# A change to a kernel

A Trainium2 kernel in raw Bass. Each change is traced through the code before it is run; then its result is given, and at the end why.

## The inputs

From the reference program:

~~~python
D_MODEL = 1024
BATCH = 1
SEQ = 256
DEPTH = 2
CTX_LEN = 256
GRID_W = 64
EPS = 1e-6
MLA_HEADS = 4
MLA_Q_RANK = 256
MLA_KV_RANK = 128
MLA_NOPE = 64
MLA_ROPE = 32
MLA_V = 64
ROPE_BASE = 10000.0
Q_BLOCK = 128
NA_HEADS = 4
NA_DIM = 64
NA_KR = 8
NA_KC = 16
ML_HEADS = 4
ML_QK = 64
ML_V = 128
ML_CHUNK = 128
N_EXPERTS = 16
D_EXPERT = 1024
EC_FACTOR = 2
MLA_W = MLA_HEADS * MLA_V
NA_W = NA_HEADS * NA_DIM
ML_W = ML_HEADS * ML_V
IN_SIZES = (MLA_Q_RANK, MLA_KV_RANK, MLA_ROPE,
            NA_W, NA_W, NA_W,
            ML_HEADS * ML_QK, ML_HEADS * ML_QK, ML_W, ML_W, 4 * ML_HEADS,
            3 * D_MODEL)
D_IN = sum(IN_SIZES)
kernel_name = 'hybrid_mla_natten_mlstm_ecmoe_diffusion'
_drawn_inputs = setup_inputs
def setup_inputs(seed: int = 0) -> dict:
    key = jax.random.key(seed)
    ks = iter(jax.random.split(key, 32))
    nrm = lambda shape, scale: jax.random.normal(next(ks), shape, jnp.float32) * scale
    L, D = DEPTH, D_MODEL
    f_bias = jnp.linspace(3.0, 6.0, ML_HEADS)
    gate_base = jnp.concatenate([jnp.zeros(ML_HEADS), f_bias, jnp.zeros(ML_HEADS), f_bias])
    return {
        'x': nrm((BATCH, SEQ, D), 1.0),
        'c': nrm((BATCH, D), 1.0),
        'ctx': nrm((BATCH, CTX_LEN, D), 1.0),
        'c_ctx': nrm((D,), 1.0),
        'w_mod': nrm((L, D, 6 * D), 0.5 * D ** -0.5),
        'b_mod': nrm((L, 6 * D), 0.02),
        'g_pre1': 1.0 + nrm((L, D), 0.02),
        'g_post1': 1.0 + nrm((L, D), 0.02),
        'g_pre2': 1.0 + nrm((L, D), 0.02),
        'g_post2': 1.0 + nrm((L, D), 0.02),
        'w_in': nrm((L, D, D_IN), D ** -0.5),
        'g_q': 1.0 + nrm((L, MLA_Q_RANK), 0.02),
        'g_kv': 1.0 + nrm((L, MLA_KV_RANK), 0.02),
        'w_uq': nrm((L, MLA_Q_RANK, MLA_HEADS, MLA_NOPE + MLA_ROPE), MLA_Q_RANK ** -0.5),
        'w_ukv': nrm((L, MLA_KV_RANK, MLA_HEADS, MLA_NOPE + MLA_V), MLA_KV_RANK ** -0.5),
        'rpb': nrm((L, NA_HEADS, 2 * NA_KR - 1, 2 * NA_KC - 1), 0.1),
        'b_ml_gates': gate_base + nrm((L, 4 * ML_HEADS), 0.1),
        'g_ml': 1.0 + nrm((L, ML_W), 0.02),
        'w_br_mla': nrm((L, MLA_W, D), MLA_W ** -0.5),
        'w_br_na': nrm((L, NA_W, D), NA_W ** -0.5),
        'w_br_ml': nrm((L, ML_W, D), ML_W ** -0.5),
        'w_out': nrm((L, D, D), D ** -0.5),
        'w_router': nrm((L, D, N_EXPERTS), D ** -0.5),
        'w_e1': nrm((L, N_EXPERTS, D, D_EXPERT), D ** -0.5),
        'w_e3': nrm((L, N_EXPERTS, D, D_EXPERT), D ** -0.5),
        'w_e2': nrm((L, N_EXPERTS, D_EXPERT, D), D_EXPERT ** -0.5),
    }
def setup_inputs(seed=0):
    import zlib
    import numpy as np
    out = dict(_drawn_inputs(seed))
    spreads = {}
    factors = {'g_post2': 3.091, 'g_q': 7.716, 'g_kv': 2.715, 'rpb': 5.281}
    for name, (base, spread) in spreads.items():
        noise = np.random.default_rng([zlib.crc32(name.encode()), seed]).standard_normal(out[name].shape)
        drawn = base * np.exp(spread * noise) if base else spread * noise
        out[name] = jnp.asarray(drawn.astype(out[name].dtype))
    for name, factor in factors.items():
        out[name] = (out[name] * factor).astype(out[name].dtype)
    return out
~~~

## The kernel

This version passes the check below. Parts that the changes do not touch are left out, as marked.

~~~python
from contextlib import ExitStack
import numpy as np
import concourse.bass as bass
from concourse import mybir
F32 = mybir.dt.float32
ALU = mybir.AluOpType
ACT = mybir.ActivationFunctionType
AX = mybir.AxisListType
P = 128
D = 1024
KD = D // P
CTX = 256
SEQ = 256
T = CTX + SEQ
EPS = 1e-6
NEG = -1e30
GRID_W = 64
HEADS = 4
Q_RANK = 256
NOPE = 64
ROPE = 32
QK = NOPE + ROPE
NA_KR, NA_KC = 8, 16
RPB_R, RPB_C = 2 * NA_KR - 1, 2 * NA_KC - 1
ML_V = 128
N_EXP = 16
CAP = 32
GROUP = P // CAP
SLOTS = 8
SLOT = 2048
BLK = SLOT // KD
# ... lines 32 to 34 left out
def rope_table():
# ... lines 36 to 38 left out
    inv = (np.float32(10000.0) ** (-np.arange(nf, dtype=np.float32) / np.float32(nf))).astype(np.float32)
    ang = (pos[:, None, :] * inv[None, :, None]).astype(np.float32)
    cos = np.repeat(np.cos(ang)[:, None], 2, 1).reshape(ROPE, SEQ)
    sin = np.stack([-np.sin(ang), np.sin(ang)], 1).reshape(ROPE, SEQ)
    return np.stack([cos, sin], 1).astype(np.float32)
class Layer:
    def __init__(self, n):
# ... lines 46 to 49 left out
        self.tq = slice(self.t0, T)
        self.nt = len(self.chunks)
        self.ns = len(self.streams)
        self.units = [(kind, 2 * hp + i, t) for kind in ("mla", "na") for hp in range(HEADS // 2) for t in self.chunks
                      for i in range(2)]
        self.pairs = [(h, d) for h in range(HEADS) for d in range(2)]
        self.M = CAP * self.ns
        self.NT = P // self.M
        self.NW = D // self.NT
UNITS0, PAIRS0 = 32, 8
LAYER0 = dict(
    params_mg=16, params=64, wgp_ready=1, wuqr_ready=1, v_ones=1, rel_loaded=16 * 2 * HEADS, rel_mm=1, rel_turned=1, rel_ready=1,
# ... lines 62 to 68 stand in the diff
    x_post1=4, x_post2=4, logit_parts=4, lgT_ready=4, logits=4, logits_used=4, lg_shift=1, lg_exp=1, aff_ready=1, affT_tr=1, rank_ready=1, rank_tr=1,
    hot_ready=16, rows_scaled=16, weighted=4, gathered=16, gt_tr=4, gt_ready=4, xs_lat=8, xs_ctx=8, silu=N_EXP,
    hid_ready=N_EXP, hid_tr=N_EXP, hidT_ready=N_EXP, y_taken=N_EXP,
    scattered=32, ya_added=33,
)
def before(name, l):
    return LAYER0[name] * l
# ... lines 76 to 94 left out
            loads += [("mod", *MOD_GROUPS[o], k) for o, k in mods_first(layer, step)]
        if 1 <= jp < KD // 2 - 1:
            loads += [("branch", layer, jp + 1)]
    loads += [("out", layer, nb) for nb in range(D // BLK)]
    return loads
def ring_loads(layer):
# ... lines 101 to 107 stand in the diff
    turn = 0
    for name in 2 * PROJECTIONS:
        if name[:2] in ("nq", "nk", "nv"):
            b = 7
        elif name[:4] == "gate" and name[4] != "_":
            b = 6 + int(name[4]) % 2
# ... lines 114 to 120 left out
def pj_index(l, name):
    return l * len(PROJECTIONS) + PROJECTIONS.index(name)
# ... lines 123 to 166 left out
def backbone(nc, x, c, ctx, c_ctx, w_mod, b_mod, g_pre1, g_post1, g_pre2, g_post2, w_in, g_q, g_kv, w_uq, w_ukv,
             rpb, b_ml_gates, g_ml, w_br_mla, w_br_na, w_br_ml, w_out, w_router, w_e1, w_e3, w_e2, rope, out):
    with ExitStack() as stack:
# ... lines 170 to 172 left out
        def sem(name):
            if name not in sems:
                sems[name] = stack.enter_context(nc.semaphore(name))
            return sems[name]
# ... lines 177 to 192 left out
        wuq = sb("wuq", 2, HEADS, QK + ROPE)
# ... lines 194 to 198 left out
        vcol = sb("vcol", 32)
# ... lines 200 to 208 left out
        arena = sb("arena", ARENA)
        def view(at, *dims):
            n = int(np.prod(dims))
            assert at + n <= ARENA, (at, dims)
            v = arena[:, at:at + n]
            if len(dims) == 1:
                return v
            names = "abcde"[:len(dims)]
            return v.rearrange(f"p ({' '.join(names)}) -> p {' '.join(names)}",
                               **{k: d for k, d in zip(names, dims)})
        hT = view(0, KD, T)
        mT = view(4096, HEADS, T)
# ... lines 221 to 226 left out
        sgo = view(14352, HEADS, T)
        mv1 = view(10240, 4, HEADS, ML_V + 1)
        hml = view(12304, 4, HEADS, ML_V)
# ... lines 230 to 232 left out
        R3 = view(21008, 3, T)
        gcol = view(22544, 4, 64)
        enm = view(22800, 4, 64)
        xn1 = view(12304, 4, D)
        junk1 = view(19968, D)
        cq = view(10240, 2, T)
# ... lines 239 to 262 stand in the diff
        junk_y = view(12288, D)
        hots, Srs, Sgs = ([view(19968 + 512 * b, 2, 2, P), view(19200 + 256 * b, 1, 2, P)] for b in range(3))
        mod4_acc = [view(at, 512) for at in (13312, 13824, 21504, 22912)]
        XTs = [view(8192, 4, KD, P), view(6144, 4, KD, P)]
        XSTs = [[view(8192 + 2048 * b, KD, GROUP, 64) for b in range(2)],
                [view(8192 + 1024 * b, KD, GROUP, 32) for b in range(2)]]
# ... lines 269 to 276 left out
        affT = view(22144, SEQ)
        lgT = view(22400, T)
        wk = [view(22400 + 256 * b, SEQ) for b in range(2)]
        GT = view(22400, 2, SEQ)
        msk = view(22912, SEQ)
        csum = view(23168, SEQ)
        pmT = view(23424, 2, 32)
        shl = view(23488, 2, N_EXP)
        wuq_flat = wuq.rearrange("p k h e -> p (k h e)")
        wrs = wuq_flat[:, 0:512].rearrange("p (s k e) -> p s k e", s=2, k=KD)
        wsh = wuq_flat[:, 512:768].rearrange("p (s k e) -> p s k e", s=2, k=KD)
        ps = stack.enter_context(nc.psum_tensor("ps", [P, 8, 512], F32))
        COL_C, COL_GQ, COL_GKV, COL_GML = 0, 16, 20, 22
# ... lines 290 to 302 left out
        used = sem("weights_used")
# ... lines 304 to 306 left out
        def _(sp):
            sp.dma_start(vrow[0:8, :], c.rearrange("a (k p) -> (a k) p", p=P)).then_inc(small, 16)
            sp.dma_start(vrow[8:16, :], c_ctx.rearrange("(k p) -> k p", p=P)).then_inc(small, 16)
            sp.dma_start(vrow[16:20, :], g_q.rearrange("l (k p) -> (l k) p", p=P)).then_inc(small, 16)
            sp.dma_start(vrow[20:22, :], g_kv).then_inc(small, 16)
            sp.dma_start(vrow[22:30, :], g_ml.rearrange("l (k p) -> (l k) p", p=P)).then_inc(small, 16)
            sp.dma_start(rope_t[64:96, :, :], rope).then_inc(small, 16)
            for s, src in ((1, x), (0, ctx)):
                sp.dma_start(X[:, 2 * s:2 * s + 2, :], src.rearrange("a (c p) d -> p (a c) d", p=P)).then_inc(sem("x_loaded"), 16)
            def spare_free(l, name):
                if name[:3] == "mix" and name[3:].isdigit():
                    sp.wait_ge(sem("mg_branch"), before("mg_branch", l) + 24)
                    if l == 0:
                        sp.wait_ge(sem("mod_part"), 2 * KD + 4 + int(name[3:]) + 1)
                elif name == "ctx_rows":
                    sp.wait_ge(sem("n1_xn"), before("n1_xn", l) + 4)
                elif name == "mixer_consts":
                    sp.wait_ge(sem("roped"), before("roped", l) + 1)
                    sp.wait_ge(sem("proj_ready"), pj_index(l, "v3") + 1)
                elif name == "old_rows":
# ... lines 327 to 333 stand in the diff
                    sp.wait_ge(sem("x_post1"), before("x_post1", l) + layers[l].nt)
                elif name == "yg":
                    sp.wait_ge(sem("n2_rstd"), before("n2_rstd", l) + layers[l].nt)
                    sp.wait_ge(sem("mod_summed"), 3)
                elif name == "xst1":
                    sp.wait_ge(sem("logit_parts"), before("logit_parts", l) + layers[l].nt)
                else:
                    sp.wait_ge(sem("wo_ready"), before("wo_ready", l) + 4 * layers[l].nt)
            def load(n, dst, src):
                if isinstance(SLOT_OF[n], str):
                    spare_free(0 if n < BASE[1] else 1, SLOT_OF[n])
                elif PREVIOUS[n] is not None:
                    sp.wait_ge(used, PREVIOUS[n] + 1)
                sp.dma_start(dst, src).then_inc(landed(n), 16)
            for l in range(2):
                n_ring, n_expert = BASE[l], BASE[l] + len(ring_loads(l))
                for (kind, lw, *a), j in issue_order(l):
                    if kind == "mod4":
                        sp.wait_ge(sem("mg_branch"), 24)
                        if a[0] >= 4:
                            sp.wait_ge(sem("mod_part"), 2 * KD + a[0] - 3)
                        g = MOD_GROUPS[4][1]
                        sp.dma_start(spare_slots[f"mix{a[0] % 4}"], w_mod[1, a[0] * P:(a[0] + 1) * P, g * SLOT:(g + 1) * SLOT])\
# ... lines 357 to 359 left out
                    if kind == "branch":
                        jp = a[0]
                        if jp < 2:
                            sp.wait_ge(sem("attn_score"), before("attn_score", l) + len(layers[l].units) // 2 + 1)
                        else:
                            sp.wait_ge(sem("mg_branch"), before("mg_branch", l) + 6 * (jp - 1))
                        cols = slice(jp * BLK, (jp + 1) * BLK)
                        for k0, w in ((0, w_br_mla), (2, w_br_na), (4, w_br_ml)):
                            k1 = k0 + w.shape[1] // P
# ... lines 369 to 384 left out
            for s in range(2):
                sp.wait_ge(sem("x_post2"), before("x_post2", 1) + s + 1)
                sp.dma_start(out[0, s * P:(s + 1) * P, :], X[:, 2 + s, :]).then_inc(sem("out_stored"), 16)
            sp.wait_ge(sem("out_stored"), 32)
        @block.gpsimd
        def _(pool):
# ... lines 391 to 400 left out
            def params_mla(l):
                for k in range(2):
                    pool.dma_start(wuq[:, k, :, 0:QK], w_uq[l, k * P:(k + 1) * P, :, :]).then_inc(sem("params"), 16)
# ... lines 404 to 476 left out
            def gates_weights(l):
# ... lines 478 to 481 left out
                for d in range(2):
                    for f in range(2):
                        at = (2 * d + f) * HEADS
                        own(pool.tensor_copy(gate_sum[:, f, d, 0:HEADS], sum4[:, at:at + HEADS]))
                pool.nop().then_inc(sem("wgp_ready"), 1)
            def rope_weights(l):
# ... lines 488 to 492 left out
                pool.nop().then_inc(sem("wuqr_ready"), 1)
# ... lines 494 to 497 left out
            def rel_bias(l):
                pool.wait_ge(sem("sc_ready"), before("sc_ready", l) + HEADS)
                for r in range(2):
                    for h in range(HEADS):
                        at = ((l * HEADS + h) * RPB_R + NA_KR - 1 - 2 - r) * RPB_C + NA_KC - GRID_W
                        src = bass.AP(rpb.tensor, at, [[1, GRID_W], [RPB_C, 6], [1, GRID_W]])
                        pool.dma_start(BT[64 * r:64 * r + 64, h, :, :], src).then_inc(sem("rel_loaded"), 16)
                pool.wait_ge(sem("rel_turned"), before("rel_turned", l) + 1)
                half = NA_KC // 2
# ... lines 507 to 515 left out
            for l in range(2):
                for f in range(2):
                    for d in range(2):
                        p0 = 64 * f + 32 * d
                        at = (2 * d + f) * HEADS
# ... lines 521 to 531 left out
            def router_weights(l):
                pool.wait_ge(sem("router_loaded"), 64 * (l + 1))
                pool.wait_ge(sem("mod_col"), 6 if l else 3)
                pool.wait_ge(sem("proj_ready"), pj_index(l, "q3") + 1)
# ... lines 536 to 543 left out
            for l, L in enumerate(layers):
# ... lines 545 to 552 left out
                for g in range(GROUPS):
# ... lines 554 to 563 left out
                    if g == 0:
                        pool.wait_ge(used, expert_load(l, 1, 1, 3) + 1 if l == 0 else expert_load(l, 0, 2, 3) + 1)
# ... lines 566 to 572 left out
        def _(pe):
            taken = [0]
            def next_slot():
                n = taken[0]
                taken[0] += 1
                pe.wait_ge(landed(n), 16 * USE[n])
                return w_slot(n)
            def transpose(o, i, n):
                return pe.transpose(o, i, ident[0:n, 0:n])
            def mod_product(o, k):
# ... lines 583 to 586 left out
                mm.then_inc(used, 1)
# ... lines 588 to 591 left out
                    pe.wait_ge(sem("mod_part"), KD * (o - 2) + k + 1)
# ... lines 593 to 604 left out
                        pe.wait_ge(sem("mod_part"), KD * (o - 1))
# ... lines 606 to 647 left out
            slot_done = [False]
            def project(l, name, o, pairs, release=False):
                i = pj_index(l, name)
                assert i == pj[0]
                pj[0] += 1
                if BANK_USED_BY[i] is not None:
                    pe.wait_ge(sem("proj_taken"), BANK_USED_BY[i] + 1)
                for k, (a, b) in enumerate(pairs):
                    mm = pe.matmul(o(ps[:, PROJECTION_BANK[i], :]), a, b, start=k == 0, stop=k == len(pairs) - 1)
                    if k == 0 and slot_done[0]:
                        mm.then_inc(used, 1)
                        slot_done[0] = False
                mm.then_inc(sem("proj_ready"), 1)
                slot_done[0] |= release
            def blk(w, n=BLK):
                return w[:, 0:KD * n].rearrange("p (k n) -> p k n", k=KD)
            def feature_major(l, name, w, j, tok, release):
                project(l, name, lambda b: b[:, tok],
                        [(w[:, k, j * P:(j + 1) * P], hT[:, k, tok]) for k in range(KD)], release)
# ... lines 667 to 669 left out
            for l, L in enumerate(layers):
                tq = L.tq
# ... lines 672 to 689 left out
                def parts_of(name, stationary, ready):
# ... lines 691 to 693 left out
                    if BANK_USED_BY[i] is not None:
                        pe.wait_ge(sem("proj_taken"), BANK_USED_BY[i] + 1)
# ... lines 696 to 706 left out
                pe.wait_ge(sem("proj_taken"), pj_index(l, "gate_parts") + 1)
# ... lines 708 to 724 left out
                pe.wait_ge(sem("proj_taken"), pj[0])
# ... lines 726 to 774 left out
                feature_major(l, "ckv", w, 0, slice(0, T), False)
                parts_of("kr_parts", lambda k: w[:, k, P:P + ROPE], False)
                slot_done[0] = True
                w_cq = blk(next_slot())
                for j in range(2):
                    feature_major(l, f"cq{j}", w_cq, j, tq, j == 1)
                i = pj_index(l, "kr")
                assert i == pj[0]
                pj[0] += 1
                pe.wait_ge(sem("proj_taken"), pj_index(l, "kr_parts") + 1)
                pe.wait_ge(sem("proj_taken"), BANK_USED_BY[i] + 1)
                pe.matmul(ps[64:96, PROJECTION_BANK[i], :], sum4[:, :], kr_parts, start=True, stop=True).then_inc(used, 1)
                slot_done[0] = False
                pe.matmul(ps[96:128, PROJECTION_BANK[i], 0:SEQ], sum4_turned[:, :], kr_parts[:, CTX:T], start=True, stop=True)\
                    .then_inc(sem("proj_ready"), 1)
                pe.wait_ge(sem("proj_taken"), pj_index(l, "ckv") + 1)
                project(l, "ckv_sum", lambda b: b[:, :], [(ones[:, :], sq[:, 2, :])])
                pe.wait_ge(sem("proj_taken"), pj_index(l, "cq1") + 1)
                project(l, "cq_sum", lambda b: b[:, tq], [(ones[:, :], sq[:, k, tq]) for k in range(2)])
                pe.wait_ge(sem("rel_loaded"), before("rel_loaded", l) + 2 * HEADS * 16)
                pe.wait_ge(sem("num_used"), before("num_used", l) + len(L.pairs) * L.nt // 2)
                bt = BT.rearrange("p h d c -> p (h d c)")
# ... lines 797 to 829 stand in the diff
                def score(i):
                    kind, h, t = L.units[i]
                    nkey = T if t >= 2 else CTX
                    if i >= 2:
                        pe.wait_ge(sem("attn_exp"), before("attn_exp", l) + i - 1)
                    p0 = 64 * (h % 2)
                    if kind == "mla":
                        a, b = qT[0:QK, h, t * P:(t + 1) * P], kT[0:QK, h, 0:nkey]
# ... lines 838 to 840 left out
                def turn(i):
# ... lines 842 to 846 left out
                    for j in range(nk_):
                        mm = transpose(ps[:, 2 + i % 2, j * P:(j + 1) * P], Pa[i % 2][:, j * P:(j + 1) * P], P)
                    mm.then_inc(sem("attn_tr"), 1)
                def values(i):
                    kind, h, t = L.units[i]
                    nk_ = 4 if t >= 2 else 2
                    v = vM if kind == "mla" else nv
# ... lines 854 to 856 left out
                    for j in range(nk_):
                        for b in range(2):
                            mm = pe.matmul(ps[64 * b:64 * b + 64, 4 + i // 2 % 2, 0:P], v[:, j, (h + b) * 64:(h + b + 1) * 64],
                                           PT[b][:, j * P:(j + 1) * P], start=j == 0, stop=j == nk_ - 1)
                    mm.then_inc(sem("attn_v"), 1)
                def gate_products(n0, n1):
                    for n in range(n0, n1):
                        f, k = divmod(n, KD)
                        g = pj_index(l, f"gate{f}")
                        if n % (2 * KD) == 0:
                            gate_w[0] = blk(next_slot())
                        if k == 0:
                            assert g == pj[0]
                            pj[0] += 1
                            if BANK_USED_BY[g] is not None:
                                pe.wait_ge(sem("proj_taken"), BANK_USED_BY[g] + 1)
                        mm = pe.matmul(ps[:, PROJECTION_BANK[g], tq], gate_w[0][:, k, (f % 2) * P:(f % 2 + 1) * P], hT[:, k, tq],
# ... lines 874 to 882 stand in the diff
                    if i < nu:
                        score(i)
                    if i < nu:
                        gate_products(6 * KD * i // nu, 6 * KD * (i + 1) // nu)
                    if 1 <= i <= nu:
# ... lines 888 to 891 left out
                pe.wait_ge(sem("proj_taken"), pj[0])
                pe.nop().then_inc(used, 1)
                u = 0
                for jp in range(KD // 2):
                    wb = branches[jp % 2]
                    pe.wait_ge(sem(f"branch_landed_{jp % 2}"), 48 * (2 * l + jp // 2 + 1))
                    for m in range(3):
                        if jp:
                            wg = blk(next_slot())
                        for half in range(2):
                            if u >= 3:
                                pe.wait_ge(sem("mg_used"), before("mg_used", l) + u - 2)
                            cols = slice(half * P, (half + 1) * P)
# ... lines 905 to 909 left out
                            k0, src = ((0, aT["mla"]), (2, aT["na"]), (4, mT))[m]
                            nk_ = 4 if m == 2 else 2
                            freed = 0
                            for k in range(nk_):
# ... lines 914 to 917 left out
                                if freed and k == nk_ - 2:
                                    mm.then_inc(used, freed)
                            mm.then_inc(sem("mg_branch"), 1)
# ... lines 921 to 933 left out
                pe.wait_ge(sem("merged"), before("merged", l) + KD)
                wo = [blk(next_slot()) for nb in range(D // BLK)]
                o = 0
                for t in L.chunks:
                    for nb in range(D // BLK):
                        if o >= 6:
                            pe.wait_ge(sem("wo_taken"), before("wo_taken", l) + o - 5)
                        for k in range(KD):
                            mm = pe.matmul(ps[:, o % 6, 0:BLK], merged[:, k, t * P:(t + 1) * P], wo[nb][:, k, :],
                                           start=k == 0, stop=k == KD - 1)
                            if k == 0 and t == L.chunks[-1] and nb:
                                mm.then_inc(used, 1)
# ... lines 946 to 953 left out
                pe.nop().then_inc(used, 1)
# ... lines 955 to 981 left out
                def logit_sums(j):
                    t = L.chunks[j]
                    at = (t % 2 * L.ns + L.streams.index(t // 2)) * N_EXP
# ... lines 985 to 997 left out
                    pe.wait_ge(sem("mod_part"), 3 * KD)
# ... lines 999 to 1041 left out
                def scatter(g):
# ... lines 1043 to 1045 left out
                    for o in range(NB_):
                        si, c2, half = o // 4, (o // 2) % 2, o % 2
# ... lines 1048 to 1051 left out
                def expert_in(e, m):
                    for q in range(4):
# ... lines 1054 to 1069 left out
                        mm.then_inc(used, 1)
# ... lines 1071 to 1075 left out
                def expert_out(e):
# ... lines 1077 to 1079 left out
                    for q in range(4):
# ... lines 1081 to 1087 left out
                        mm.then_inc(used, 1)
                gather(0)
                for e in range(N_EXP + 1):
# ... lines 1091 to 1094 left out
                    g, at = divmod(e, GROUP)
# ... lines 1096 to 1116 left out
        def _(act):
# ... lines 1118 to 1127 left out
            def exp_ln():
                act.preload_act_table_set("natural_log_exp_and_others")
# ... lines 1130 to 1137 left out
            def norm_ctx(l, which, dst):
                n = f"n{which}"
                sc, sh = ((SC1, SH1), (SC2, SH2))[which - 1]
                for k in range(KD):
                    act.wait_ge(sem(f"{n}_tr"), before(f"{n}_tr", l) + k + 1)
                    act.activation(dst[:, k, 0:CTX], ps[:, k % 2, 0:CTX], ACT.Identity, bias=mod_col(l, sh, k, 0),
                                   scale=mod_col(l, sc, k, 0)).then_inc(sem(f"{n}_ctx"), 1)
            pj = [0]
            def bank(l, name):
                i = pj_index(l, name)
                assert i == pj[0]
                pj[0] += 1
                act.wait_ge(sem("proj_ready"), i + 1)
                return ps[:, PROJECTION_BANK[i], :]
            def took(ins):
                ins.then_inc(sem("proj_taken"), 1)
            def took_plain(o, i, func=ACT.Copy, scale=1.0):
                took(act.activation(o, i, func, scale=scale))
# ... lines 1156 to 1164 left out
            for l, L in enumerate(layers):
                tq, nt = L.tq, L.nt
# ... lines 1167 to 1172 left out
                if l == 0:
                    for k in range(KD):
                        act.wait_ge(sem("n1_tr"), k + 1)
                        copy(hT[:, k, 0:CTX], ps[:, k % 2, 0:CTX]).then_inc(sem("raw_ctx"), 1)
# ... lines 1177 to 1225 left out
                for t in L.chunks:
                    for h in range(HEADS):
# ... lines 1228 to 1232 left out
                b = bank(l, "ckv")
                copy(ckv, b)
                took(act.activation(sq[:, 2, :], b, ACT.Square))
                took_plain(kr_parts, bank(l, "kr_parts"))
                for c2 in range(2):
                    b = bank(l, f"cq{c2}")
                    copy(cq[:, c2, tq], b[:, tq])
                    took(act.activation(sq[:, c2, tq], b[:, tq], ACT.Square))
                b = bank(l, "kr")
                copy(kT[64:96, :, 0:CTX], b[64:96, 0:CTX].rearrange("p (a t) -> p a t", a=1).to_broadcast([32, HEADS, CTX]))
                copy(kr_a, b[64:96, CTX:T])
                took(copy(kr_b, b[96:128, 0:SEQ]))
                for j, (name, n_) in ((1, ("ckv_sum", P)), (0, ("cq_sum", Q_RANK))):
                    b = bank(l, name)
# ... lines 1247 to 1267 stand in the diff
                    if i >= 2:
                        act.wait_ge(sem("attn_v"), before("attn_v", l) + i // 2)
                    copy(PT[i % 2][:, 0:n_], ps[:, 2 + i % 2, 0:n_]).then_inc(sem("attn_pt"), 1)
                nu = len(L.units)
                for i in range(nu + 1):
                    if i < nu:
                        n_ = T if L.units[i][2] >= 2 else CTX
# ... lines 1275 to 1277 left out
                        act.activation(Pa[i % 2][:, 0:n_], ps[:, i % 2, 0:n_], ACT.Exp, bias=stat[:, 32 + i % 2:33 + i % 2],
# ... lines 1279 to 1281 left out
                    for f in range(6):
                        if i < nu and gate_step(f, nu) == i:
                            took_plain(early[f][:, tq], bank(l, f"gate{f}")[:, tq])
                act.wait_ge(sem("attn_o"), before("attn_o", l) + nu // 2)
                act.wait_ge(sem("proj_taken"), pj[0])
                for u in range(24):
# ... lines 1288 to 1292 left out
                    act.activation(sg_m[u % 3][:, tq], src[:, tq], ACT.Sigmoid).then_inc(sem("mg_sig"), 1)
# ... lines 1294 to 1296 left out
                def gate_rows_taken(which, G):
                    for si, s in enumerate(L.streams):
                        for half in range(2):
                            act.wait_ge(sem(f"g{which}_ready"), before(f"g{which}_ready", l) + 2 * si + half + 1)
                            copy(G[:, s, 512 * half:512 * half + 512], ps[:, gate_bank(which, 2 * si + half), :]).then_inc(sem(f"g{which}_taken"), 1)
# ... lines 1302 to 1370 left out
                for e in range(N_EXP + 1):
                    if e < N_EXP:
                        act.wait_ge(used, expert_load(l, e, 0, 3) + 1)
# ... lines 1374 to 1379 left out
                    g, at = divmod(e, GROUP)
# ... lines 1381 to 1397 left out
        def _(dve):
# ... lines 1399 to 1403 left out
            def mod_row(o):
# ... lines 1405 to 1408 left out
                else:
                    dve.wait_ge(used, mod_loaded(o))
                dve.wait_ge(sem("mod_rows_ready"), o + 1)
                own(dve.tensor_tensor(dst, ps[:, 6, :], b_row[:, :], ALU.add))
                dve.scalar_tensor_tensor(out=dst, in0=dst, scalar=one_add[:, g:g + 1], in1=g_row[:, :],
                                         op0=ALU.add, op1=ALU.mult).then_inc(sem("mod_row"), 1)
# ... lines 1415 to 1419 left out
                    dve.wait_ge(sem("mod_part"), done_)
# ... lines 1421 to 1428 left out
                ins.then_inc(sem("mod_part"), 1)
# ... lines 1430 to 1433 left out
                dve.wait_ge(sem("mod_part"), 2 * KD + k)
# ... lines 1435 to 1441 left out
                ins.then_inc(sem("mod_part"), 1)
            def norm_rows(l, which, j, t, dst):
# ... lines 1444 to 1448 left out
                dve.tensor_scalar(a, b, stat[:, t:t + 1], None, ALU.mult).then_inc(sem(f"{n}_xn"), 1)
            def norm_lat(l, which, hdst):
                n = f"n{which}"
                sc, sh = ((SC1, SH1), (SC2, SH2))[which - 1]
                for k in range(KD):
                    dve.wait_ge(sem(f"{n}_tr"), before(f"{n}_tr", l) + k + 1)
                    dve.tensor_scalar(hdst[:, k, CTX:T], ps[:, 2 + k % 2, 0:SEQ], mod_col(l, sc, k, 1), mod_col(l, sh, k, 1),
                                      ALU.mult, ALU.add).then_inc(sem(f"{n}_lat"), 1)
            dve.wait_ge(sem("consts_ready"), 1)
            for l, L in enumerate(layers):
                tq, nt = L.tq, L.nt
                for t in range(4):
                    norm_rows(l, 1, t, t, xn1)
                if l == 0:
                    for k in range(KD):
                        dve.wait_ge(sem("n1_tr"), k + 1)
                        dve.tensor_copy(hT[:, k, CTX:T], ps[:, 2 + k % 2, 0:SEQ]).then_inc(sem("raw_lat"), 1)
# ... lines 1466 to 1475 left out
                dve.wait_ge(sem("proj_taken"), pj_index(l, "gate_rows") + 1)
                fg = slice(64, 128)
                dve.scalar_tensor_tensor(out=rA[fg, :], in0=rF[fg, :], scalar=-1.0, in1=rF[fg, :],
                                         op0=ALU.mult, op1=ALU.max).then_inc(sem("abs_f"), 1)
# ... lines 1480 to 1559 left out
                dve.tensor_tensor(hv, hv, rb, ALU.mult).then_inc(sem("hn_ready"), 1)
                dve.wait_ge(small, 16 * 6)
                cos, sin = rope_t[64:96, 0, :], rope_t[64:96, 1, :]
                dve.wait_ge(sem("proj_taken"), pj_index(l, "kr") + 1)
                own(dve.tensor_tensor(kr_a, kr_a, cos, ALU.mult))
                own(dve.tensor_tensor(kr_b, kr_b, sin, ALU.mult))
                def heads(a):
                    return a.rearrange("p (a t) -> p a t", a=1).to_broadcast([32, HEADS, SEQ])
                dve.tensor_tensor(kT[64:96, :, CTX:T], heads(kr_a), heads(kr_b), ALU.add)
                dve.wait_ge(sem("proj_taken"), pj_index(l, "cq_sum") + 1)
                for c2 in range(2):
                    at = COL_GQ + 2 * l + c2
                    dve.scalar_tensor_tensor(out=cq[:, c2, tq], in0=cq[:, c2, tq], scalar=vcol[:, at:at + 1],
                                             in1=rs2[0][:, tq], op0=ALU.mult, op1=ALU.mult)
                dve.scalar_tensor_tensor(out=ckv, in0=ckv, scalar=vcol[:, COL_GKV + l:COL_GKV + l + 1],
                                         in1=rs2[1], op0=ALU.mult, op1=ALU.mult).then_inc(sem("lowrank_ready"), 1)
# ... lines 1576 to 1593 stand in the diff
                    dve.wait_ge(sem("attn_score"), before("attn_score", l) + i + 1)
                    if kind == "na" and t >= 2:
                        d0 = 2 - 2 * (t - 2)
                        loc = ps[:, i % 2, CTX:T]
                        dve.wait_ge(sem("rel_ready"), before("rel_ready", l) + 1)
                        own(dve.tensor_tensor(loc, loc, BT[:, h, d0:d0 + 4, :].rearrange("p d c -> p (d c)"), ALU.add))
                    dve.tensor_reduce(stat[:, 32 + i % 2:33 + i % 2], ps[:, i % 2, 0:n_], AX.X, ALU.max, negate=True)\
                        .then_inc(sem("attn_max"), 1)
                def normalise(i):
                    n_ = T if L.units[i][2] >= 2 else CTX
                    dve.wait_ge(sem("attn_exp"), before("attn_exp", l) + i + 1)
                    own(dve.reciprocal(stat[:, 36 + i % 2:37 + i % 2], stat[:, 34 + i % 2:35 + i % 2]))
                    dve.tensor_scalar(Pa[i % 2][:, 0:n_], Pa[i % 2][:, 0:n_], stat[:, 36 + i % 2:37 + i % 2], None, ALU.mult)\
# ... lines 1607 to 1620 left out
                for u in range(24):
                    jp, m, half = u // 6, (u // 2) % 3, u % 2
                    dst = merged[:, 2 * jp + half, tq]
                    dve.wait_ge(sem("mg_sig"), before("mg_sig", l) + u + 1)
                    dve.wait_ge(sem("mg_branch"), before("mg_branch", l) + u + 1)
                    if m == 0:
                        dve.tensor_tensor(dst, sg_m[u % 3][:, tq], ps[:, 3 + u % 3, tq], ALU.mult).then_inc(sem("mg_used"), 1)
                    else:
# ... lines 1629 to 1632 left out
                        if m == 2:
                            ins.then_inc(sem("merged"), 1)
                            dve.wait_ge(sem("merged"), before("merged", l) + 2 * jp + half + 1)
# ... lines 1636 to 1659 left out
                def logits_of(j):
# ... lines 1661 to 1665 left out
                    dve.scalar_tensor_tensor(out=lg[:, a, :], in0=ps[:, 3 + 4 * (j % 2), a * N_EXP:(a + 1) * N_EXP],
                                             scalar=stat[:, t:t + 1], in1=shl[:, si, :],
                                             op0=ALU.mult, op1=ALU.add).then_inc(sem("logits_used"), 1)
# ... lines 1669 to 1693 left out
                dve.tensor_tensor(af, lgs, per_token(60), ALU.mult).then_inc(sem("aff_ready"), 1)
# ... lines 1695 to 1709 left out
                def one_hot(g):
# ... lines 1711 to 1713 left out
                    for si in range(ns):
                        for c2 in range(2):
                            at = si * N_EXP + GROUP * g
# ... lines 1717 to 1733 left out
                def scatter_add(g):
                    for o in range(NB_):
                        si, c2, half = o // 4, (o // 2) % 2, o % 2
# ... lines 1737 to 1740 left out
                for e in range(N_EXP + 1):
                    g, at = divmod(e, GROUP)
# ... lines 1743 to 1748 left out
                    if e < N_EXP:
                        dve.wait_ge(sem("silu"), before("silu", l) + e + 1)
                        dve.wait_ge(used, expert_load(l, e, 1, 3) + 1)
                        dve.tensor_tensor(hids[l][:, 0:NW], sghs[l][:, 0:NW], ps[:, 1, 0:NW], ALU.mult)\
                            .then_inc(sem("hid_ready"), 1)
                    if e:
                        ee = (e - 1) % GROUP
                        dve.wait_ge(used, expert_load(l, e - 1, 2, 3) + 1)
                        for j in range(4):
                            si, at = y_piece(L, j)
# ... lines 1759 to 1811 left out
~~~

## The check

Each version is built for the chip and then run in the instruction-level simulator with its race detector on. The run must end, and the outputs must be finite and agree with the reference within bounds. A version can fail by a data race, a semaphore race, a deadlock, NaN or inf, wrong values, a read of memory that it has not written, or a refusal by the build. The simulator fills memory that was never written with NaN and refuses most reads of bytes that still belong to an earlier tile.

## Change 1, to the kernel above

~~~diff
--- before.py
+++ after.py
@@ -62,7 +62,7 @@
     n1_rstd=4, n1_xn=4, n1_tr=KD, n1_lat=KD, n1_ctx=KD, n2_rstd=4, router_scaled=1, shift_ready=1, xt_lo=4, xt_hi=4, xt_act=4, xt_dve=4,
     abs_f=1, log1p=1, rows_ready=1, rows_tr=1, cols_ready=1, sc_ready=HEADS, nm_ready=PAIRS0, e1_ready=4 * PAIRS0,
     exp_done=4 * PAIRS0, p_ready=PAIRS0, num_ready=2 * PAIRS0, num_used=2 * PAIRS0, head_rstd=1, hn_ready=1,
-    hm_tr=HEADS, mlstm_out=HEADS, lowrank_ready=1, roped=1,
+    hm_tr=HEADS, mlstm_out=HEADS, hm_taken=HEADS, lowrank_ready=1, roped=1,
     attn_score=UNITS0, attn_max=UNITS0, attn_exp=UNITS0, attn_p=UNITS0, attn_tr=UNITS0, attn_pt=UNITS0,
     attn_v=UNITS0 // 2, attn_o=UNITS0 // 2, mg_gate=18, mg_sig=24, mg_branch=24, mg_used=24, merged=KD,
     wo_ready=16, wo_taken=16, g1_ready=4, g1_taken=4, g2_ready=4, g2_taken=4, post1_rstd=4, post2_rstd=4,
@@ -101,7 +101,7 @@
     return [w for w in weight_loads(layer) if w[0] != "branch"]
 PROJECTIONS = ["gate_parts", "mq0", "gate_rows", "mq1", "mk0", "mk1", *(f"mv{h}{t}" for h in range(2) for t in range(4)),
       "nq0", "nq1", "nk0", "nk1", *(f"nv{t}" for t in range(4)), "ckv", "kr_parts", "cq0", "cq1", "kr", "ckv_sum", "cq_sum",
-      *(f"mo{h}" for h in range(HEADS)), "k0", "k1", *(f"v{t}" for t in range(4)), *(f"q{h}" for h in range(HEADS)),
+      "mo0", "mo1", *(f"q{h}" for h in range(HEADS)), "k0", "k1", *(f"v{t}" for t in range(4)), "mo2", "mo3",
       *(f"gate{f}" for f in range(6))]
 PROJECTION_BANK, BANK_USED_BY = [], []
 def _assign_banks():
@@ -239,24 +239,24 @@
         ckv = view(11264, T)
         sq = view(21520, 3, T)
         rs2 = [view(11776, T), view(23056, T)]
-        qT = view(14352, HEADS, T)
+        qT = view(12304, HEADS, T)
         kT = view(16400, HEADS, T)
-        vM = view(21520, 4, HEADS * 64)
+        vM = view(22544, 4, HEADS * 64)
         krt = view(9728, 2, SEQ)
         kr_a, kr_b = (krt[64:96, b, :] for b in range(2))
-        qrt = view(12800, HEADS, SEQ)
+        qrt = view(21520, HEADS, SEQ)
         nq = view(18448, 2, T)
         nk = view(19472, 2, T)
         nv = view(20496, 4, HEADS * 64)
-        early = [view(at, T) for at in (10240, 10752, 11264, 13824, 22544, 23056)]
+        early = [view(at, T) for at in (10240, 10752, 11264, 11776, 21520, 22032)]
         BT = view(8192, HEADS, 6, GRID_W)
-        Pa = [view(11776 + 512 * b, T) for b in range(2)]
-        PT = [view(12800 + 512 * b, T) for b in range(2)]
-        branches = [view(14336 + SLOT * b, SLOT).rearrange("p (k n) -> p k n", k=KD) for b in range(2)]
+        Pa = [view(14352 + 512 * b, T) for b in range(2)]
+        PT = [view(15376 + 512 * b, T) for b in range(2)]
+        branches = [view(12304 + 4096 * b, SLOT).rearrange("p (k n) -> p k n", k=KD) for b in range(2)]
         merged = view(8192, KD, T)
-        sg_m = [view(12288 + 512 * b, T) for b in range(3)]
-        tmp_m = view(20480, T)
-        mod_acc = [view(20992, SLOT), view(18432, SLOT)]
+        sg_m = [view(14352 + 512 * b, T) for b in range(3)]
+        tmp_m = view(15888, T)
+        mod_acc = [view(20992, SLOT), view(18448, SLOT)]
         Ym = view(14336, 4, D)
         G1 = view(18432, 2, D)
         tmp1 = view(20480, D)
@@ -327,7 +327,7 @@
                     sp.wait_ge(sem("mod_tr"), 6)
                 elif name == "ya0":
                     if l:
-                        sp.wait_ge(sem("mg_branch"), before("mg_branch", l) + 18)
+                        sp.wait_ge(sem("merged"), before("merged", l) + KD)
                     else:
                         sp.wait_ge(sem("x_post1"), 2)
                 elif name in ("ya1", "gains"):
@@ -797,33 +797,32 @@
                 for b in range(3):
                     mm = pe.matmul(ps[:, 4 + b, :], flip[:, :], bt[:, 512 * b:512 * b + 512], start=True, stop=True)
                 mm.then_inc(sem("rel_mm"), 1)
-                for half in range(2):
-                    w = blk(next_slot())
-                    for j in range(2):
-                        feature_major(l, f"mo{2 * half + j}", w, j, tq, j == 1)
+                pe.wait_ge(sem("hn_ready"), before("hn_ready", l) + 1)
+                pe.wait_ge(sem("rel_turned"), before("rel_turned", l) + 1)
                 def turn_heads(hs):
                     for h in hs:
                         if h >= 2:
-                            pe.wait_ge(sem("mlstm_out"), before("mlstm_out", l) + h - 1)
+                            pe.wait_ge(sem("hm_taken"), before("hm_taken", l) + h - 1)
                         for t in L.chunks:
                             mm = transpose(ps[:, 4 + h % 2, t * P:(t + 1) * P], hml[:, t, h, :], P)
-                            if slot_done[0]:
-                                mm.then_inc(used, 1)
-                                slot_done[0] = False
                         mm.then_inc(sem("hm_tr"), 1)
-                pe.wait_ge(sem("hn_ready"), before("hn_ready", l) + 1)
-                pe.wait_ge(sem("rel_turned"), before("rel_turned", l) + 1)
                 turn_heads((0, 1))
+                w = blk(next_slot())
+                for j in range(2):
+                    feature_major(l, f"mo{j}", w, j, tq, j == 1)
+                    if j == 0:
+                        turn_heads((2, 3))
                 pe.wait_ge(sem("lowrank_ready"), before("lowrank_ready", l) + 1)
+                pe.wait_ge(sem("wuqr_ready"), before("wuqr_ready", l) + 1)
+                for h in range(HEADS):
+                    project(l, f"q{h}", lambda b: b[:, tq], [(wuq[:, k, h, :], cq[:, k, tq]) for k in range(2)])
                 for hp in range(HEADS // 2):
                     project(l, f"k{hp}", lambda b: b[:, :], [(wukv[:, 0, hp * P:(hp + 1) * P], ckv[:, :])])
                 for t in range(4):
                     project(l, f"v{t}", lambda b: b[:, 0:256], [(ckv[:, t * P:(t + 1) * P], wukv[:, 1, :])])
-                turn_heads((2, 3))
-                pe.wait_ge(sem("wuqr_ready"), before("wuqr_ready", l) + 1)
-                for h in range(HEADS):
-                    project(l, f"q{h}", lambda b: b[:, tq], [(wuq[:, k, h, :], cq[:, k, tq]) for k in range(2)])
-                pe.wait_ge(sem("mlstm_out"), before("mlstm_out", l) + HEADS)
+                w = blk(next_slot())
+                for j in range(2):
+                    feature_major(l, f"mo{2 + j}", w, j, tq, j == 1)
                 pe.wait_ge(sem("proj_taken"), pj[0])
                 pe.wait_ge(sem("roped"), before("roped", l) + 1)
                 pe.wait_ge(sem("rel_turned"), before("rel_turned", l) + 1)
@@ -874,9 +873,10 @@
                                        start=k == 0, stop=k == KD - 1, skip_group_check=True)
                         if k == KD - 1:
                             mm.then_inc(sem("proj_ready"), 1)
-                        if n and n % (2 * KD) == 0:
+                        if n % (2 * KD) == 0:
                             mm.then_inc(used, 1)
                 gate_w = [None]
+                slot_done[0] = False
                 nu = len(L.units)
                 pe.wait_ge(sem("rel_turned"), before("rel_turned", l) + 1)
                 for i in range(nu + 2):
@@ -1247,21 +1247,24 @@
                     cols = tq if j == 0 else slice(0, T)
                     own(act.activation(rs2[j][:, cols], b[:, cols], ACT.Ln, bias=eps_t[:, 0:1], scale=1.0 / n_))
                     took(act.activation(rs2[j][:, cols], rs2[j][:, cols], ACT.Exp, scale=-0.5))
+                for h in range(2):
+                    took_plain(sgo[:, h, tq], bank(l, f"mo{h}")[:, tq], ACT.Sigmoid)
+                scale = float(np.float32(QK) ** np.float32(-0.5))
+                act.wait_ge(sem("hm_tr"), before("hm_tr", l) + HEADS)
                 for h in range(HEADS):
-                    took_plain(sgo[:, h, tq], bank(l, f"mo{h}")[:, tq], ACT.Sigmoid)
-                exp_ln()
+                    b = bank(l, f"q{h}")
+                    act.activation(qT[0:QK, h, tq], b[0:QK, tq], ACT.Copy, scale=scale)
+                    took_plain(qrt[64:96, h, :], b[QK:P, CTX:T], scale=scale)
                 for hp in range(HEADS // 2):
                     b = bank(l, f"k{hp}")
                     copy(kT[0:64, 2 * hp, :], b[0:64, :])
                     took_plain(kT[0:64, 2 * hp + 1, :], b[64:128, :])
                 for t in range(4):
                     took_plain(vM[:, t, :], bank(l, f"v{t}")[:, 0:256])
-                scale = float(np.float32(QK) ** np.float32(-0.5))
+                for h in range(2, HEADS):
+                    took_plain(sgo[:, h, tq], bank(l, f"mo{h}")[:, tq], ACT.Sigmoid)
+                exp_ln()
                 act.wait_ge(sem("mlstm_out"), before("mlstm_out", l) + HEADS)
-                for h in range(HEADS):
-                    b = bank(l, f"q{h}")
-                    act.activation(qT[0:QK, h, tq], b[0:QK, tq], ACT.Copy, scale=scale)
-                    took_plain(qrt[64:96, h, :], b[QK:P, CTX:T], scale=scale)
                 def pt_copy(i):
                     n_ = T if L.units[i][2] >= 2 else CTX
                     act.wait_ge(sem("attn_tr"), before("attn_tr", l) + i + 1)
@@ -1576,18 +1579,20 @@
                 dve.wait_ge(sem("rel_mm"), before("rel_mm", l) + 1)
                 dve.tensor_copy(BT.rearrange("p h d c -> p (h d c)").rearrange("p (b n) -> p b n", b=3), ps[:, 4:7, :])\
                     .then_inc(sem("rel_turned"), 1)
-                dve.wait_ge(sem("proj_taken"), pj_index(l, "mo3") + 1)
                 for h in range(HEADS):
                     dve.wait_ge(sem("hm_tr"), before("hm_tr", l) + h + 1)
                     at = COL_GML + 4 * l + h
-                    dve.scalar_tensor_tensor(out=mT[:, h, tq], in0=ps[:, 4 + h % 2, tq], scalar=vcol[:, at:at + 1],
-                                             in1=sgo[:, h, tq], op0=ALU.mult, op1=ALU.mult)\
-                        .then_inc(sem("mlstm_out"), 1)
+                    dve.tensor_scalar(mT[:, h, tq], ps[:, 4 + h % 2, tq], vcol[:, at:at + 1], None, ALU.mult)\
+                        .then_inc(sem("hm_taken"), 1)
                 dve.wait_ge(sem("proj_taken"), pj_index(l, "q3") + 1)
                 ql = qT[64:96, :, CTX:T]
                 own(dve.tensor_tensor(ql, ql, heads(cos), ALU.mult))
                 own(dve.tensor_tensor(qrt[64:96, :, :], qrt[64:96, :, :], heads(sin), ALU.mult))
                 dve.tensor_tensor(ql, ql, qrt[64:96, :, :], ALU.add).then_inc(sem("roped"), 1)
+                dve.wait_ge(sem("hm_taken"), before("hm_taken", l) + HEADS)
+                for h in range(HEADS):
+                    dve.wait_ge(sem("proj_taken"), pj_index(l, f"mo{h}") + 1)
+                    dve.tensor_tensor(mT[:, h, tq], mT[:, h, tq], sgo[:, h, tq], ALU.mult).then_inc(sem("mlstm_out"), 1)
                 def row_max(i):
                     kind, h, t = L.units[i]
                     n_ = T if t >= 2 else CTX
~~~

### Trace

1. Hunks in order.
- `LAYER0` gains `hm_taken=HEADS`.
- `PROJECTIONS` becomes mo0, mo1, q0-3, k0-1, v0-3, mo2, mo3, gates.
- Views move: `qT` to 12304, `vM` to 22544, `qrt` to 21520, `early`, `Pa`, `PT`, `branches`, `sg_m`, `tmp_m`, `mod_acc[1]`.
- The `ya0` wait in layer 1 goes from `mg_branch` +18 to `merged` +KD.
- The PE order of turns, mo, q, k, v changes, with `used` and the `mlstm_out` wait.
- `gate_products` releases a slot at n=0 too.
- ACT takes banks in the new order and waits `hm_tr`.
- DVE splits the mT product into `hm_taken` and a later `mlstm_out`.

2. Does each engine take projections in list order? PE issues turns 0,1; mo0; turns 2,3; mo1; q0-3; k0-1; v0-3; mo2, mo3. That matches the list, so `assert i == pj[0]` holds. ACT takes mo0, mo1, q, k, v, mo2, mo3, then the gates: the same. The number of round-robin names is unchanged. `BANK_USED_BY` is built from the list; the bank rule's remaining lines are left out.

3. Is `used` still incremented once per slot? After the kr matmul `slot_done` is False. mo1 sets it, and q0's k=0 matmul increments `used`; q0 has two pairs, so `proj_ready` sits on the other matmul. mo3 sets it; `slot_done[0] = False` follows, and gate n=0 increments instead. Gates then increment at n=16 and n=32, and the later `pe.nop` frees the third. Old total: one at mo2, one at the transpose, two in the gates, one nop, which is 5. New total: q0, n=0, n=16, n=32, nop, which is 5 in the same slot order. The turns of heads 2,3 between mo0 and mo1 no longer touch `used`, and `slot_done` is False there. The count closes.

4. Is there a wait cycle? PE turn h=2 waits `hm_taken` 1, h=3 waits 2. DVE makes these after `rel_turned` from `hm_tr` 1 and 2, which precede mo0 on PE; the DVE loop no longer waits for a projection. ACT waits `hm_tr` 4 after taking mo1; PE issues those turns before mo1. DVE then waits q3 and produces `roped` before it waits for mo0 to mo3. So `mixer_consts`, which needs `roped` and v3, needs neither mo2 nor mo3, even if SP issues it before that block. `wuqr_ready` comes from Pool; its printed waits nearby are `sc_ready` and `rel_turned`, both earlier. No cycle appears in these lines.

5. `qT` 12304..14352 lies exactly on `hml` (4·4·128 = 2048). Can ACT write qT[0] while heads are still read? `act.wait_ge(sem("hm_tr"), before("hm_tr", l) + HEADS)` stands ahead of the first q write, and the fourth count is on head 3's last transpose. Closed for both layers: 4, then 8.

6. `qrt` 21520..22544 lies on `sq[0]` and `sq[1]`; ACT has already consumed `cq_sum`, which followed their reads. `vM` 22544..23568 lies on `sq[2]` and `rs2[1]` (23056..23568). DVE reads rs2[1] for ckv and then increments `lowrank_ready`; PE waits for that before v0, and ACT for `proj_ready`. The old gcol and enm words there belong to the mLSTM stage, which precedes `hn_ready` and the num waits.

7. `Pa` 14352..15376 and `PT` 15376..16400 cover `sgo`. DVE reads sgo[3] for the fourth `mlstm_out`; ACT waits for all four before its first Exp into Pa. PT follows that on ACT. DVE's normalise waits `attn_exp`, which ACT's Exp increments after ACT's wait for all four, so it is ordered after DVE's own reads of sgo. Ordered.

8. The removed PE wait on `mlstm_out` protected two things. First, PSUM banks 4 and 5, which `values` overwrites: DVE's reads of heads 2 and 3 come before `roped`, which PE still waits for. The Trainium skill states VectorE's queue is strict FIFO, and the passing code already rests on a later DVE increment covering earlier ops (`lowrank_ready` for cq). Second, mT for branch m=2: ACT's first Exp follows `mlstm_out` 4, and PE's turns, values and branches follow that exponential through the attention semaphores.

9. The in-place product on mT is a DVE write followed by a DVE read. The Trainium skill warns that the drain does not make such a pair safe. `dve.wait_ge(sem("hm_taken"), ... + HEADS)` stands between them. Operands start on the same partition; the PSUM input of the first op is a single tensor. Legal.

10. `branches[0]` 12304..14352 lies on qT, and `branches[1]` 16400..18448 on kT. SP waits `attn_score` ≥ half+1: 17 of 32 in layer 0. All MLA units come first in `units`, so score 17 is the first NA score and every read of qT and kT is complete. Pa and PT, alive to the end of attention, are outside both. Old branches[0] would have hit them; the new one does not.

11. `early`: 10240, 10752, 11264, 11776 are cq, ckv and rs2[0], dead after v3 and `lowrank_ready`. 21520 and 22032 are qrt, dead at `roped`, which PE waits for before a gate. `merged` is 8192..12288, so early[0] is merged[4] and early[3] is merged[7]. DVE writes merged[4] first at u=12, after `mg_sig` 13; early is read for u=0..5. Closed.

12. `sg_m` 14352..15888 and `tmp_m` 15888..16400 are in the old Pa/PT; ACT waits `attn_o` for the last pair first. They miss both branches. `mod_acc[1]` becomes 18448..20496, just past branches[1] and just before nv.

13. `mod_acc[0]` is 20992..23040, and early[5] at 22032 is now inside it, where 23056 was outside. Could a mod accumulation run before the sigmoid of u=5? early[4] was already partly inside and read at u=4, so the margin moves by one unit. The DVE lines placing mod work in the u loop are left out; mod loads printed are tied to jp steps. Nothing printed shows an early write.

14. `ya0` in layer 1 now waits for all 8 `merged`. The old count 18 matches the last read of branches[0] at jp=2. If SP issued a ya0 load ahead of a jp=3 gate load, PE could not finish merged. Ring order prints gates before `out`; the issue order itself is left out, so this stays a possibility without evidence.

15. On the ACT tables, sigmoid now surrounds only Copy work, and `exp_ln()` follows mo3, before the attention Exps. Values are unaffected: mT = (hm·g)·sgo is the old product, split over two instructions.

16. Forecast: the riskiest new access is qT over hml, closed by the `hm_tr` wait; the bank 4/5 reuse closes through `roped`. Remaining risk lies in the hidden mod placement against early[5] and in the ya0 issue order. No printed line fails, so a pass is forecast.

Verdict before the run: it passes the check (chance of passing: 75 in 100).

### Result

The version passed the check.

## Why change 1 passed

A near version failed with a data race:

~~~text
RaceCondition: Single-core race (core 0)
READ(arena) without proper synchronization with prior op WRITE(arena) that updates branch_landed_1 to 96, but this READ only waited on branch_landed_1 >= 48. The prior op is SDMA packets on HWDGE queue of SP (qSPDynamicHW) engines 0,1,2,3,4,5,6,7,8,9,10,11,12,13,14,15 (#65 on engine 0).
Prior Instruction I-159 :  SP DMACopy out=[dt.float32@arena_set+17424:[[23568, 128], [256, 4], [1, 256]]] in=[dt.float32@in_w_br_ml_dram_set+768:[[1024, 128], [131072, 4], [1, 256]]] queue=qSPDynamicHW mode=Copy oob_is_err=True cce_op=AluOpType.bypass single_packet=False ant_dge_precooked=True  update:S[branch_landed_1]+=16
[cut]
~~~

From that version to this one:

~~~diff
--- before.py
+++ after.py
@@ -256,6 +256,6 @@
         merged = view(8192, KD, T)
         sg_m = [view(14352 + 512 * b, T) for b in range(3)]
-        tmp_m = view(20480, T)
-        mod_acc = [view(20992, SLOT), view(18432, SLOT)]
+        tmp_m = view(15888, T)
+        mod_acc = [view(20992, SLOT), view(18448, SLOT)]
         Ym = view(14336, 4, D)
         G1 = view(18432, 2, D)
~~~

The tightest place is the end of `branches[1]`. It starts at 12304 + 4096 = 16400 and ends at 18448. `mod_acc = [view(20992, SLOT), view(18448, SLOT)]` begins exactly there and ends at 20496, where `nv` begins. Since 20480..20496 now belongs to the accumulator, `tmp_m` moves to 15888..16400, between the end of `sg_m` and `branches[1]`.

The near version kept `mod_acc[1]` at 18432..20480, which shares words 18432..18447 with `branches[1]`. The message fits: I-159 loads `w_br_ml` to 17424 with `[256, 4], [1, 256]`, that is 17424..18448, the last four blocks of `branches[1]`. It raises `branch_landed_1` to 96, the second load of that buffer in layer 0. The reader had only waited for 48. The message does not name the reader; of the two views that the repair moves, only `mod_acc[1]` touched the words that I-159 writes, so the reader is a read of `mod_acc[1]`, and it was not ordered after that second load. `tmp_m` at 20480 touched neither buffer there.

In the kernel before the change, `branches[1]` was 16384..18432, so the accumulator at 18432 merely abutted it. The rule is from the code and the message: views of `arena` alive together must be disjoint, and views that share words must have their conflicting uses ordered.

On a chip. No chip run of this version is shown, and a pass in the simulator leaves that open.

The trace in hindsight. Step 12 decided it: `mod_acc[1]` "becomes 18448..20496, just past branches[1] and just before nv", and `tmp_m` misses both branch buffers; the sums recount correctly. One label there is false: "are in the old Pa/PT". The words 14352..16400 are the new `Pa` and `PT`; the old ones were 11776..13824. The conclusion drawn, waiting for `attn_o`, is unaffected.

Step 13's doubt about `early[5]` inside `mod_acc[0]` and step 14's about the `ya0` issue order rested on left-out lines; the passing run shows no such race or deadlock in the simulator. Step 2's bank assignment also rested on left-out lines. The last step named qT over hml as riskiest, though the near version broke at the `mod_acc` boundary that step 12 had closed.

To carry over. When a buffer in a shared arena moves by a few words, recompute the end of every moved view against the start of its neighbours that are alive with it, including those used by background work that does not wait on the buffer's loads.
